# A change to a kernel

A Trainium2 kernel in Tile. Each change is traced through the code before it is run; then its result is given, and at the end why.

## The inputs

From the reference program:

~~~python
D_MODEL = 1024
BATCH = 1
SEQ = 256
DEPTH = 2
GRID_W = 64
CTX_LEN = 256
N_MOD = 9
D_FF = 2816
GLA_HEADS = 4
GLA_DK = 64
GLA_DV = 128
GLA_GATE_RANK = 16
GLA_TAU = 16.0
GLA_CHUNK = 64
FOURIER_GROUPS = 4
FOURIER_CH = 128
MLA_HEADS = 8
MLA_NOPE = 64
MLA_ROPE = 32
MLA_V = 64
MLA_Q_RANK = 384
MLA_KV_RANK = 256
ROPE_BASE = 10000.0
Q_BLOCK = 128
N_BRANCH = 3
BRANCH_W = 512
EPS = 1e-6
IN_SPLIT = (
    ('gla_q', GLA_HEADS * GLA_DK),
    ('gla_k', GLA_HEADS * GLA_DK),
    ('gla_v', GLA_HEADS * GLA_DV),
    ('gla_g', GLA_HEADS * GLA_DV),
    ('gla_a_f', GLA_GATE_RANK),
    ('gla_a_b', GLA_GATE_RANK),
    ('fourier', FOURIER_GROUPS * FOURIER_CH),
    ('mla_cq', MLA_Q_RANK),
    ('mla_ckv', MLA_KV_RANK),
    ('mla_kr', MLA_ROPE),
    ('gates', N_BRANCH * D_MODEL),
)
D_IN = sum(s for _, s in IN_SPLIT)
kernel_name = 'hybrid_gla_fnet_mla_macaron'
_drawn_inputs = setup_inputs
def setup_inputs(seed: int = 0) -> dict:
    key = jax.random.key(seed)
    ks = jax.random.split(key, 21)
    L, D = DEPTH, D_MODEL
    def nrm(k, shape, scale=1.0):
        return scale * jax.random.normal(k, shape, jnp.float32)
    return {
        'x': nrm(ks[0], (BATCH, SEQ, D)),
        'c': nrm(ks[1], (BATCH, D)),
        'ctx': nrm(ks[2], (BATCH, CTX_LEN, D)),
        'c_ctx': nrm(ks[3], (D,)),
        'w_mod': nrm(ks[4], (L, D, N_MOD * D), 0.5 * D ** -0.5),
        'b_mod': nrm(ks[5], (L, N_MOD * D), 0.01),
        'norm_pre': 1.0 + nrm(ks[6], (L, 3, D), 0.02),
        'norm_post': 1.0 + nrm(ks[7], (L, 3, D), 0.02),
        'ffn_w_gate': nrm(ks[8], (L, 2, D, D_FF), D ** -0.5),
        'ffn_w_up': nrm(ks[9], (L, 2, D, D_FF), D ** -0.5),
        'ffn_w_down': nrm(ks[10], (L, 2, D_FF, D), D_FF ** -0.5),
        'w_in': nrm(ks[11], (L, D, D_IN), D ** -0.5),
        'gla_w_decay': nrm(ks[12], (L, 2, GLA_GATE_RANK, GLA_HEADS * GLA_DK), GLA_GATE_RANK ** -0.5),
        'gla_b_decay': nrm(ks[13], (L, 2, GLA_HEADS * GLA_DK), 0.01),
        'gla_norm': 1.0 + nrm(ks[14], (L, GLA_DV), 0.02),
        'mla_q_norm': 1.0 + nrm(ks[15], (L, MLA_Q_RANK), 0.02),
        'mla_w_uq': nrm(ks[16], (L, MLA_Q_RANK, MLA_HEADS * (MLA_NOPE + MLA_ROPE)), MLA_Q_RANK ** -0.5),
        'mla_kv_norm': 1.0 + nrm(ks[17], (L, MLA_KV_RANK), 0.02),
        'mla_w_ukv': nrm(ks[18], (L, MLA_KV_RANK, MLA_HEADS * (MLA_NOPE + MLA_V)), MLA_KV_RANK ** -0.5),
        'w_branch': nrm(ks[19], (L, N_BRANCH, BRANCH_W, D), BRANCH_W ** -0.5),
        'w_out': nrm(ks[20], (L, D, D), D ** -0.5),
    }
def setup_inputs(seed=0):
    import zlib
    import numpy as np
    out = dict(_drawn_inputs(seed))
    spreads = {}
    factors = {'b_mod': 2.719,
     'norm_pre': 3.586,
     'norm_post': 5.411,
     'gla_b_decay': 8.0,
     'gla_norm': 8.0,
     'mla_q_norm': 8.0,
     'mla_kv_norm': 8.0}
    for name, (base, spread) in spreads.items():
        noise = np.random.default_rng([zlib.crc32(name.encode()), seed]).standard_normal(out[name].shape)
        drawn = base * np.exp(spread * noise) if base else spread * noise
        out[name] = jnp.asarray(drawn.astype(out[name].dtype))
    for name, factor in factors.items():
        out[name] = (out[name] * factor).astype(out[name].dtype)
    return out
~~~

## The kernel

This version passes the check below. Parts that the changes do not touch are left out, as marked.

~~~python
from contextlib import ExitStack
import numpy as np
import concourse.bass as bass
import concourse.tile as tile
from concourse import mybir
F32 = mybir.dt.float32
F32R = mybir.dt.float32r
U32 = mybir.dt.uint32
AF = mybir.ActivationFunctionType
ALU = mybir.AluOpType
AX = mybir.AxisListType
PSUM = bass.MemoryType.PSUM
L = 2
D = 1024
NT = 8
FM = 22
M0 = 3
EPS = 1e-6
TAU = 1.0 / 16.0
SM = 96.0 ** -0.5
UNIT = 1024
SUB = 512
RAW_BUFS = 4
FIRST_BUFS = 4
C_BUFS = 37
SUB_AHEAD = 8, 9
PER = 5
PER_ATT = 4
HOLD_D, HOLD_O = 6, 8
V_PRE, V_POST, V_BMOD, V_GLAN, V_QN, V_KVN, V_BDEC, NV = 0, 48, 96, 240, 242, 248, 252, 260
C_ID, C_ONE, C_R, C_MASK, C_MH, C_32, NC_ = 0, 128, 256, 384, 544, 548, 549
X_, K_, V_, G_, CKV_, CQ_, FO_, GA_ = 0, 1, 5, 9, 13, 15, 18, 22
ORDER = ((0, 1, 2), (1, 0, 3))
SEAM = {mybir.EngineType.PE, mybir.EngineType.DVE, mybir.EngineType.Activation, mybir.EngineType.Pool}
DFT = (0, 128, 256, 385, 512, 641)
N_DFT = DFT[-1]
class _Nil:
    def __getattr__(self, _):
        return self
    def __call__(self, *a, **k):
        return self
    def __getitem__(self, _):
        return self
    def __enter__(self):
        return self
    def __exit__(self, *a):
        return False
class Stream:
    def __init__(self, k, order=None):
        self.k, self.order, self.dry = k, order, order is None
        self.seen = []
        self.cur = None
        if self.dry:
            return
        self.subs = []
        self.unit_subs = []
        for u, (key, n, raw) in enumerate(order):
            ids = []
            if raw:
                ids.append(len(self.subs))
                self.subs.append((u, 0, n, True))
            else:
                h = n if n <= SUB else ((n // 128 + 1) // 2) * 128
                for o in range(0, n, h):
                    ids.append(len(self.subs))
                    self.subs.append((u, o, min(h, n - o), False))
            self.unit_subs.append(ids)
        self.dma = 0
        self.held = [], []
        self.raw_t = {}
        self.left = [len(s) for s in self.unit_subs]
        self.done_units = 0
        self.split = 0
        self.parts = {}
        self.u = -1
        self.s = -1
    def _done(self, u):
        self.left[u] -= 1
        if self.left[u] == 0:
            self.raw_t.pop(u)
    def load(self):
        k = self.k
        if self.dry:
            return
        key, n, _ = self.order[self.dma]
        first = key[0] == "wm0"
        t = k.c([n], f"raw{self.dma}") if first else k.raw_p.tile([128, n], F32, tag="raw", name=f"raw{self.dma}")
        self.held[first].append(self.dma)
        k.nc.sync.dma_start(t, k.src(key))
        self.raw_t[self.dma] = t
        self.dma += 1
    def pump(self):
        k, nc = self.k, self.k.nc
        moved = True
        while moved:
            moved = False
            while self.dma < len(self.order):
                first = self.order[self.dma][0][0] == "wm0"
                n = FIRST_BUFS if first else RAW_BUFS
                if len(self.held[first]) >= n and self.left[self.held[first][-n]]:
                    break
                self.load()
                moved = True
            while self.split < len(self.subs):
                u, o, n, raw = self.subs[self.split]
                if raw:
                    self.split += 1
                    moved = True
                    continue
                if self.split > self.s + k.ahead or u >= self.dma:
                    break
                t = k.c([2, n], f"w{self.split}", F32R)
                hi, lo = t[:, 0, :], t[:, 1, :]
                w = self.raw_t[u][:, o:o + n]
                nc.scalar.copy(hi, w)
                nc.vector.tensor_tensor(lo, w, hi.bitcast(F32), ALU.subtract)
                self.parts[self.split] = (hi, lo, n)
                self._done(u)
                self.split += 1
                moved = True
    def unit(self, key, n, raw=False):
        if self.dry:
            self.seen.append((key, n, raw))
            return _Nil()
        self.u += 1
        assert self.order[self.u] == (key, n, raw), (self.order[self.u], key, n)
        self.cur = None
        if raw:
            self.s += 1
            self.pump()
            return self.raw_t[self.u]
        self.pos = SUB
        self.cur = (None, None, 0)
    def raw_done(self):
        if not self.dry:
            self._done(self.u)
    def next(self, n=128):
        if self.dry:
            return _Nil(), _Nil()
        hi, lo, size = self.cur
        if hi is None or self.pos >= size:
            if self.cur[0] is not None:
                self.parts.pop(self.s)
            self.s += 1
            self.pump()
            hi, lo, size = self.cur = self.parts[self.s]
            self.pos = 0
        p = self.pos
        self.pos += n
        assert self.pos <= size
        return hi[:, p:p + n], lo[:, p:p + n]
class K:
    def __init__(self, nc, tc, io, order=None):
        self.nc, self.tc, self.io = nc, tc, io
        self.dry = order is None
        self.W = Stream(self, order)
    def src(self, key):
        name, idx, a, b = key
        ap = self.io[name][idx]
        return ap if a is None else ap[:, a:b]
    def pools(self, ctx):
        P = lambda **k: ctx.enter_context(self.tc.tile_pool(**k))
        self.const = P(name="const", bufs=1)
        self.raw_p = P(name="raw", bufs=RAW_BUFS)
        self.c_p = P(name="c", bufs=C_BUFS)
        self.f_p = P(name="f", bufs=3)
        self.s_p = P(name="s", bufs=7)
        self.t_p = P(name="t", bufs=3)
        self.v_p = P(name="v", bufs=6)
        self.dram_p = P(name="rows", bufs=2, space=bass.MemoryType.DRAM)
        self.mm_p = P(name="mm", bufs=3, space=PSUM)
        self.aux_p = P(name="aux", bufs=5, space=PSUM)
    def c(self, shape, name, dt=F32):
        return self.c_p.tile([128] + list(shape), dt, tag="c", name=name)
    def rows(self, n, name, dt=F32):
        ts = [self.c([min(2, n - j), 512], f"{name}{j}", dt) for j in range(0, n, 2)]
        return [ts[j // 2][:, j % 2, :] for j in range(n)]
    def split_rows(self, n, name):
        return [self.rows(n, name + w, F32R) for w in "hl"]
    def s(self, name, shape=(512,), dt=F32):
        return self.s_p.tile([128] + list(shape), dt, tag="s", name=name)
    def f(self, name, shape):
        return self.f_p.tile([128] + list(shape), F32, tag="f", name=name)
    def t(self, name, n=256):
        return self.t_p.tile([128, n], F32, tag="t", name=name)
    def v(self, name, n):
        return self.v_p.tile([128, n], F32, tag=f"v{n}", name=name)
    def mm(self, name):
        return self.mm_p.tile([128, 512], F32, tag="mm", name=name)
    def aux(self, name, shape=(512,)):
        return self.aux_p.tile([128] + list(shape), F32, tag="aux", name=name)
    def setup(self):
        nc, c = self.nc, self.const
        self.cond = c.tile([128, NT, 32], F32, name="cond")
        self.cst = c.tile([128, NC_], F32, name="cst")
        self.vec = c.tile([128, NV], F32, name="vec")
        self.wdec = c.tile([64, 2, 256], F32, name="wdec")
        self.x = c.tile([128, 4, D], F32, name="x")
        self.sink = c.tile([128, D], F32, name="sink")
        nc.scalar.dma_start(self.cond, self.io["cond"])
        for j in range(4):
            nc.sync.dma_start(self.x[:, j, :], self.io["x"][j])
        nc.scalar.dma_start(self.cst, self.io["cst"])
        nc.scalar.dma_start(self.vec, self.io["vec"])
        nc.scalar.activation(self.cond, self.cond, AF.Silu)
        self.ident = self.cst[:, C_ID:C_ID + 128]
        self.ones = self.cst[:, C_ONE:C_ONE + 128]
        self.modv = [[None] * 9 for _ in range(L)]
    def setup_late(self):
        nc = self.nc
        nc.scalar.dma_start(self.wdec, self.io["wdec"])
        self.gnh = self.const.tile([128, L], F32, name="gnh")
        nc.vector.tensor_scalar(self.gnh, self.vec[:, V_GLAN:V_GLAN + L], 0.5, None, ALU.mult)
        self.cond_rows()
    def cond_rows(self):
        nc = self.nc
        self.cbc = [self.c([1024], f"cbc{r}") for r in range(2)]
        for r in range(2):
            nc.scalar.dma_start(self.cbc[r], self.io["crow"][r:r + 1, :].broadcast_to([128, 1024]))
            nc.scalar.activation(self.cbc[r], self.cbc[r], AF.Silu)
        self.junk = self.c([1024], "junk")
    def mod_finish(self, l, i, m, ts=slice(0, NT)):
        nc = self.nc
        n = ts.stop - ts.start
        o = V_BMOD + (l * 9 + i) * NT
        mt = m[:, ts, :]
        vb = lambda o: self.vec[:, o + ts.start:o + ts.stop].unsqueeze(2).broadcast_to([128, n, 2])
        nc.vector.tensor_tensor(mt, mt, vb(o), ALU.add)
        which, part = divmod(i, 3)
        g = (l * 3 + which) * NT
        if part == 1:
            nc.vector.scalar_tensor_tensor(mt, mt, 1.0, vb(V_PRE + g), ALU.add, ALU.mult)
        elif part == 2:
            nc.vector.scalar_tensor_tensor(mt, mt, 1.0 if which == 1 else 0.5, vb(V_POST + g), ALU.mult, ALU.mult)
    def mod_tile(self, name):
        m = self.const.tile([128, 32], F32, name=name)
        self.nc.gpsimd.memset(m, 0.0)
        return m, m.rearrange("p (r t) -> p t r", r=2)[:, 0:NT, :]
    def mod_chunk(self, l, i):
        nc = self.nc
        whole, m = self.mod_tile(f"m{l}_{i}")
        rs = [1] if l == L - 1 and i > 4 else [0, 1]
        for t in range(NT):
            w = self.W.unit(("wmod", (l, i, t), None, None), 1024, raw=True)
            for r in rs:
                nc.vector.scalar_tensor_tensor(w if r else self.junk, w, 1.0, self.cbc[r], ALU.mult, ALU.mult,
                                               accum_out=m[:, t, r:r + 1])
            self.W.raw_done()
            if t < NT - 1:
                yield
        self.mod_finish(l, i, m)
        self.modv[l][i] = m
        if i % 3 == 2:
            rows = self.dram_p.tile([32, 128], F32, tag="rows", name=f"rows{l}_{i}")
            tr = self.t("rowt", 32)
            nc.vector.transpose(tr, whole)
            nc.sync.dma_start(rows.rearrange("c (b q) -> b c q", q=32), tr)
            self.rows_of[l, i] = rows
    def gate_rows(self, l, i, rs):
        rows = self.rows_of[l, i]
        out = {}
        for r in rs:
            out[r] = self.c([D], f"gr{r}")
            row = rows[16 * r:16 * r + NT, :].rearrange("t q -> (t q)").unsqueeze(0)
            self.nc.sync.dma_start(out[r], row.broadcast_to([128, D]))
        return out
    def first_mod(self, t, m2, ps):
        nc = self.nc
        ps = ps[:, 64 * t:64 * t + 64]
        for u in range(2):
            w = self.W.unit(("wm0", (t, u), None, None), 1024, raw=True)
            for k4 in range(4):
                kt = 4 * u + k4
                for g in range(4):
                    o = 256 * k4 + 64 * g
                    nc.tensor.matmul(ps[32 * g:32 * g + 32, :], lhsT=self.cond[:, kt, :], rhs=w[:, o:o + 64],
                                     start=kt == 0, stop=kt == NT - 1)
            self.W.raw_done()
        tr = self.t("modt", 64)
        nc.vector.transpose(tr, ps)
        tr = tr.rearrange("p (a r) -> p a r", r=32)
        for a in range(2):
            nc.vector.tensor_copy(m2[a][:, t, :], tr[:, a, 0:2])
            self.mod_finish(0, a, m2[a], slice(t, t + 1))
    def start(self):
        nc = self.nc
        self.new_h("h00")
        mps = self.aux("mod")
        m2 = [self.mod_tile(f"m0_{a}")[1] for a in range(2)]
        self.modv[0][0:2] = m2
        ss, v, r = self.v("xs", 4), self.v("xv", 4), self.v("xr", 4)
        for j in range(4):
            xj = self.x[:, j, :]
            if j % 2:
                nc.vector.scalar_tensor_tensor(self.c([D], "xsq"), xj, 1.0 / D, xj, ALU.mult, ALU.mult, accum_out=ss[:, j:j + 1])
            else:
                nc.scalar.activation(self.sink, xj, AF.Square, scale=D ** -0.5, accum_out=ss[:, j:j + 1])
        nc.vector.tensor_scalar(v, ss, EPS, None, ALU.add)
        nc.gpsimd.tensor_tensor(r, v, self.cst[:, C_MH:C_MH + 4], ALU.pow)
        self.first_mod(0, m2, mps)
        nt = [self.c([2, 512], f"nt{u}") for u in range(4)]
        for hf in range(2):
            ns = []
            for j in (2 * hf, 2 * hf + 1):
                ns.append(self.c([D], f"n{j}"))
                if j % 2:
                    nc.vector.tensor_scalar(ns[-1], self.x[:, j, :], r[:, j:j + 1], None, ALU.mult)
                else:
                    nc.scalar.activation(ns[-1], self.x[:, j, :], AF.Copy, scale=r[:, j:j + 1])
            for u, p in enumerate(self.turned(ns)):
                (nc.scalar.copy if u % 2 else nc.vector.tensor_copy)(nt[u][:, :, 256 * hf:256 * hf + 256], p)
        pg = [self.mm("pg") for _ in range(M0)]
        pu = [self.aux("pu") for _ in range(M0)]
        for t in range(NT):
            if t:
                self.first_mod(t, m2, mps)
            for hf in range(2):
                self.pre_tile(0, 0, hf, t, nt[t // 2][:, t % 2, 256 * hf:256 * hf + 256])
            self.W.unit(("wgu0", (t,), None, None), M0 * 256)
            for m in range(M0):
                for p in (pg[m], pu[m]):
                    hi, lo = self.W.next()
                    self.acc(p, hi, lo, self.hi[t], self.lo[t], t == 0, t == NT - 1)
            if t == 3:
                self.setup_late()
        return list(zip(pg, pu))
    def rstd(self, sqs, invd, name):
        return self.rstd_of(self.sums(sqs, name), invd, name)
    def sums(self, sqs, name, n=256):
        nc = self.nc
        cps = self.aux(name + "c")
        for c in range(n // 128):
            for i, sq in enumerate(sqs):
                nc.tensor.matmul(cps[:, c:c + 1], lhsT=sq[:, 128 * c:128 * c + 128], rhs=self.ones[:, 0:1],
                                 start=i == 0, stop=i == len(sqs) - 1)
        return cps[:, 0:n // 128]
    def rstd_of(self, sums, invd, name):
        nc = self.nc
        nb = sums.shape[1] if not self.dry else 0
        v = self.v(name + "v", nb)
        nc.vector.tensor_scalar(v, sums, invd, EPS, ALU.mult, ALU.add)
        r = self.v(name + "r", nb)
        nc.gpsimd.tensor_tensor(r, v, self.cst[:, C_MH:C_MH + nb], ALU.pow)
        bc = self.aux(name + "b")
        for c in range(nb):
            nc.tensor.matmul(bc[:, 128 * c:128 * c + 128], lhsT=r[:, c:c + 1].broadcast_to([128, 128]), rhs=self.ident,
                             start=True, stop=True)
        return bc[:, 0:128 * nb]
    def new_h(self, name):
        self.hi, self.lo = self.split_rows(NT, name)
    def turned(self, ns):
        out = [self.aux("pt", (2, 256)) for _ in range(4)]
        for j, n in enumerate(ns):
            self.turn_tile(out, j, n)
        return out
    def turn_tile(self, out, j, n):
        for t in range(NT):
            self.nc.tensor.transpose(out[t // 2][:, t % 2, 128 * j:128 * j + 128], n[:, 128 * t:128 * t + 128], self.ident)
    def pre_tile(self, l, which, hf, t, n):
        nc = self.nc
        sl = slice(256 * hf, 256 * hf + 256)
        A, B = self.modv[l][3 * which + 1][:, t, hf:hf + 1], self.modv[l][3 * which][:, t, hf:hf + 1]
        tmp = self.t("pnt")
        hi, lo = self.hi[t][:, sl], self.lo[t][:, sl]
        nc.scalar.activation(hi, n, AF.Identity, bias=B, scale=A)
        if t % 2 == 0:
            nc.vector.tensor_scalar(tmp, n, A, B, ALU.mult, ALU.add)
            nc.vector.tensor_tensor(lo, tmp, hi.bitcast(F32), ALU.subtract)
        else:
            nc.scalar.activation(tmp, n, AF.Identity, bias=B, scale=A)
            nc.gpsimd.tensor_tensor(lo, tmp, hi.bitcast(F32), ALU.subtract)
    def mean_eps(self, sa, sb):
        v = self.v("nv", 1)
        self.nc.vector.scalar_tensor_tensor(v, sa, EPS, sb, ALU.add, ALU.add)
        return v
    def root(self, v):
        r = self.v("nr", 1)
        self.nc.gpsimd.tensor_tensor(r, v, self.cst[:, C_MH:C_MH + 1], ALU.pow)
        return r
    def residual(self, j, r, out):
        nc = self.nc
        sx = self.v("sx", 2)
        for h in range(2):
            sl = slice(512 * h, 512 * h + 512)
            xj = self.x[:, j, sl]
            nc.vector.scalar_tensor_tensor(xj, self.y[j][:, sl], r, xj, ALU.mult, ALU.add)
            if out:
                nc.sync.dma_start(self.io["out"][j - 2][:, sl], xj)
            else:
                nc.scalar.activation(self.sink[:, sl], xj, AF.Square, scale=D ** -0.5, accum_out=sx[:, h:h + 1])
        return sx
    def normed_x(self, j, r):
        n = self.c([D], f"n{j}")
        self.nc.vector.tensor_scalar(n, self.x[:, j, :], r, None, ALU.mult)
        return n
    def acc(self, ps, hi, lo, rhi, rlo, first, last):
        nc = self.nc
        nc.tensor.matmul(ps, lhsT=hi, rhs=rhi, start=first, stop=False)
        nc.tensor.matmul(ps, lhsT=lo, rhs=rhi, start=False, stop=False)
        nc.tensor.matmul(ps, lhsT=hi, rhs=rlo, start=False, stop=last)
    def dense(self, key, rhi, rlo, t0, name):
        ps = self.mm(name)
        nk = len(rhi)
        self.W.unit(key, nk * 128)
        for kt in range(nk):
            hi, lo = self.W.next()
            self.acc(ps[:, t0:512], hi, lo, rhi[kt][:, t0:512], rlo[kt][:, t0:512], kt == 0, kt == nk - 1)
        return ps
    def dense_pair(self, keys, t0, names):
        if t0:
            self.late()
            return [self.dense(k, self.hi, self.lo, t0, n) for k, n in zip(keys, names)]
        out, blocks = [], []
        for key, n in zip(keys, names):
            self.W.unit(key, 1024)
            blocks.append([self.W.next() for _ in range(NT)])
            out.append((self.aux if len(out) > 2 else self.mm)(n))
        for hf in range(2):
            sl = slice(256 * hf, 256 * hf + 256)
            for kt in range(NT):
                for ps, bl in zip(out, blocks):
                    hi, lo = bl[kt]
                    self.acc(ps[:, sl], hi, lo, self.hi[kt][:, sl], self.lo[kt][:, sl], kt == 0, kt == NT - 1)
                if hf == 0 and kt == NT - 4:
                    self.late()
        return out
    def halves(self, t0):
        return range(t0 // 256, 2)
    def down(self, key, ahi, alo, t0, gate, name, nxt, hold):
        nc = self.nc
        n = len(ahi)
        tiles = range(t0 // 128, 4)
        y = self.y = {j: self.c([D], f"{name}y{j}") for j in tiles}
        ss = {j: self.v(f"ss{j}", 2) for j in tiles}
        g = None
        def mul(ps, kt, w, j):
            sl = slice(128 * j, 128 * j + 128)
            hi, lo = ahi[kt][:, sl], alo[kt][:, sl]
            nc.tensor.matmul(ps, lhsT=hi, rhs=w[0], start=kt == 0, stop=False)
            nc.tensor.matmul(ps, lhsT=hi, rhs=w[1], start=False, stop=False)
            nc.tensor.matmul(ps, lhsT=lo, rhs=w[0], start=False, stop=kt == n - 1)
        def evac(ps, j, h):
            sl = slice(512 * h, 512 * h + 512)
            nc.scalar.activation(self.sink[:, sl], ps, AF.Square, scale=D ** -0.5, accum_out=ss[j][:, h:h + 1])
            nc.vector.tensor_tensor(y[j][:, sl], ps, g[j // 2][:, sl], ALU.mult)
        for h in range(2):
            ps = {j: (self.mm if h and j < 3 else self.aux)(name) for j in tiles}
            held = []
            for kt in range(n):
                if kt % 2 == 0:
                    self.W.unit(key(h, kt // 2), 1024)
                w = self.W.next(512)
                if h and kt >= n - hold:
                    held.append((kt, w))
                else:
                    for j in tiles:
                        mul(ps[j], kt, w, j)
                if g is None and kt == 1:
                    g = self.gate_rows(*gate, self.halves(t0))
                if kt % 2:
                    yield
            if h == 0:
                for j in tiles:
                    evac(ps[j], j, h)
        if nxt:
            self.new_h(f"h{nxt[0]}{nxt[1]}")
        with self.tc.manual_schedule(engines=SEAM):
            self.seam(list(tiles), held, ps, mul, evac, ss, nxt)
    def seam(self, tiles, held, ps, mul, evac, ss, nxt):
        full, last = len(tiles) == 4, tiles[-1]
        ns, sx = {}, {}
        turned = [self.aux("pt", (2, 256)) for _ in range(4)] if full and nxt else None
        def half(hf, banks, ts=range(NT)):
            for t in ts:
                self.pre_tile(*nxt, hf, t, banks[t // 2][:, t % 2, :])
        def close(j):
            ns[j] = self.normed_x(j, self.root(self.mean_eps(sx[j][:, 0:1], sx[j][:, 1:2])))
        for j in tiles:
            for i, (kt, w) in enumerate(held):
                if turned and j == last and i == 2 * len(held) // 3:
                    self.turn_tile(turned, 1, ns[1])
                mul(ps[j], kt, w, j)
            if turned and j == last:
                half(0, turned, range(2))
            evac(ps[j], j, 1)
            if nxt and j > tiles[0]:
                close(j - 1)
            r = self.root(self.mean_eps(ss[j][:, 0:1], ss[j][:, 1:2]))
            if turned and j == last:
                half(0, turned, range(2, 4))
            sx[j] = self.residual(j, r, nxt is None)
            if turned and j == last - 1:
                self.turn_tile(turned, 0, ns[0])
        if nxt:
            if turned:
                half(0, turned, range(4, 6))
            close(last)
            if turned:
                half(0, turned, range(6, NT))
            self.late = lambda: half(1, self.turned([ns[2], ns[3]]))
    def ffn(self, l, i, t0, nxt):
        nc = self.nc
        ahi, alo = [], []
        pend = None
        def epi(m, pg, pu):
            sg = self.s("sg")
            nc.scalar.activation(sg[:, t0:512], pg[:, t0:512], AF.Silu)
            nc.vector.tensor_tensor(sg[:, t0:512], sg[:, t0:512], pu[:, t0:512], ALU.mult)
            if m % 2 == 0:
                self.at = self.split_rows(2, f"a{m}")
            h, lo = self.at[0][m % 2], self.at[1][m % 2]
            nc.scalar.copy(h[:, t0:512], sg[:, t0:512])
            nc.vector.tensor_tensor(lo[:, t0:512], sg[:, t0:512], h[:, t0:512].bitcast(F32), ALU.subtract)
            ahi.append(h)
            alo.append(lo)
        key = lambda m, w: ("wgu", (l, i, m, w), None, None)
        if (l, i) == (0, 0):
            ps = self.start()
            self.mods = [self.mod_chunk(a, b) for a in range(L) for b in range(9) if (a, b) > (0, 1)]
        else:
            if self.mods:
                self.cond_rows()
            ps = []
            for m in range(0, 2, 2):
                ms = range(2)
                p = self.dense_pair([key(m_, w) for m_ in ms for w in range(2)], t0, ["pg", "pu"] * len(ms))
                ps += [(p[j], p[j + 1]) for j in range(0, len(p), 2)]
        for m, p in enumerate(ps):
            epi(m, *p)
        for m in range(len(ps), FM):
            pg = self.dense(key(m, 0), self.hi, self.lo, t0, "pg")
            yield
            pu = self.dense(key(m, 1), self.hi, self.lo, t0, "pu")
            epi(m, pg, pu)
            yield
        yield from self.down(lambda h, u: ("wd", (l, i, h, u), None, None), ahi, alo, t0, (l, 6 * i + 2), "d", nxt, HOLD_D)
    def mixer(self, l, ctx_out, nxt):
        nc = self.nc
        t0 = 0 if ctx_out else 256
        self.two = ctx_out
        W = self.W
        tabq = self.c([2, 512], "tabq")
        nc.scalar.dma_start(tabq, self.io["tabq"])
        def zin(idx, tt, name):
            return self.dense(("win", (l, idx), None, None), self.hi, self.lo, tt, name)
# ... lines 546 to 548 left out
        zr = self.s("zr")
        nc.vector.tensor_tensor(zr[64:128, :], zx[64:128, :], tabq[64:128, 0, :], ALU.mult)
        ps = self.aux("rk")
        nc.tensor.matmul(ps, lhsT=self.cst[64:128, C_R:C_R + 128], rhs=zr[64:128, :], start=True, stop=True)
        rk = self.s("rks")
        nc.scalar.copy(rk, ps)
# ... lines 555 to 557 left out
        for j in range(2):
# ... lines 559 to 561 left out
            ps = zin(K_ + 1 + 2 * j, t0, "zq")
            nc.scalar.activation(kq[j][1][:, t0:512], ps[:, t0:512], AF.Copy, scale=0.125)
            yield
        vt = self.rows(4, "vt")
        pv = [self.aux(f"v{c}") for c in range(4)]
        for u in range(4):
            W.unit(("win", (l, V_ + u), None, None), 1024)
            for j in range(2):
                kt = 2 * u + j
                hi, lo = W.next(512)
                for c in range(4):
                    sl = slice(128 * c, 128 * c + 128)
                    nc.tensor.matmul(pv[c], lhsT=self.hi[kt][:, sl], rhs=hi, start=kt == 0, stop=False)
                    nc.tensor.matmul(pv[c], lhsT=self.hi[kt][:, sl], rhs=lo, start=False, stop=False)
                    nc.tensor.matmul(pv[c], lhsT=self.lo[kt][:, sl], rhs=hi, start=False, stop=kt == NT - 1)
            yield
        for c in range(4):
# ... lines 579 to 581 left out
        for pr in range(2):
            sg = self.c([2, 512], "sgl")
            for j in range(2):
                ps = zin(G_ + 2 * pr + j, t0, "zg")
                th = self.s("th")
                nc.scalar.activation(th[:, t0:512], ps[:, t0:512], AF.Tanh, scale=0.5)
                nc.vector.scalar_tensor_tensor(sg[:, j, t0:512], th[:, t0:512], 1.0, ps[:, t0:512], ALU.add, ALU.mult)
                yield
            glas.append(self.gla(l, t0, pr, dec[pr], kq[pr], vt, sg, ya))
        for g in glas:
            self.add_chain(g)
        def normed(idx, n, tt, nv, name):
            z = self.rows(n, name + "z")
            accq = None
            for j in range(n):
                ps = zin(idx + j, tt, name)
                nc.scalar.copy(z[j][:, tt:512], ps[:, tt:512])
                sq = self.s(name + "q")
                nc.scalar.activation(sq[:, tt:512], ps[:, tt:512], AF.Square)
                if accq is None:
                    accq = sq
                else:
                    nc.gpsimd.tensor_tensor(accq[:, tt:512], accq[:, tt:512], sq[:, tt:512], ALU.add)
                yield
            rows = self.rows(2 * n, name, F32R)
            out = [rows[:n], rows[n:]]
            for hf in self.halves(tt):
                sl = slice(256 * hf, 256 * hf + 256)
                bc = self.rstd([accq[:, sl]], 1.0 / (128 * n), name)
                for j in range(n):
                    tmp = self.t(name + "t")
                    nc.vector.scalar_tensor_tensor(tmp, z[j][:, sl], self.vec[:, nv + j:nv + j + 1], bc, ALU.mult, ALU.mult)
                    nc.scalar.copy(out[0][j][:, sl], tmp)
                    nc.vector.tensor_tensor(out[1][j][:, sl], tmp, out[0][j][:, sl].bitcast(F32), ALU.subtract)
            self.ret = out
        yield from normed(CKV_, 2, 0, V_KVN + 2 * l, "ckv")
# ... lines 618 to 628 left out
        def keys(p):
            W.unit(("wukn", (l,), 256 * p, 256 * p + 256), 256)
            ps = self.mm("kn")
            for kt in range(2):
                hi, lo = W.next()
                self.acc(ps, hi, lo, ckv[0][kt], ckv[1][kt], kt == 0, kt == 1)
            hi, lo = self.split_rows(2, f"kk{p}")
            for j in range(2):
                a, b = slice(64 * j, 64 * j + 64), slice(64 - 64 * j, 128 - 64 * j)
                nc.scalar.copy(hi[j][a, :], ps[a, :])
                nc.vector.tensor_tensor(lo[j][a, :], ps[a, :], hi[j][a, :].bitcast(F32), ALU.subtract)
                nc.scalar.copy(hi[j][b, :], rk[b, :])
                nc.gpsimd.tensor_tensor(lo[j][b, :], rk[b, :], hi[j][b, :].bitcast(F32), ALU.subtract)
            return hi, lo
        vm = self.rows(4, "vm")
        W.unit(("wukv", (l,), None, None), 1024)
        pv = [self.aux(f"vm{c}") for c in range(4)]
        for kt in range(2):
            hi, lo = W.next(512)
            for c in range(4):
                sl = slice(128 * c, 128 * c + 128)
                nc.tensor.matmul(pv[c], lhsT=ckv[0][kt][:, sl], rhs=hi, start=kt == 0, stop=False)
                nc.tensor.matmul(pv[c], lhsT=ckv[0][kt][:, sl], rhs=lo, start=False, stop=False)
                nc.tensor.matmul(pv[c], lhsT=ckv[1][kt][:, sl], rhs=hi, start=False, stop=kt == 1)
        for c in range(4):
            (nc.scalar.copy if c % 2 else nc.vector.tensor_copy)(vm[c], pv[c])
        yield
        yc = [[], []]
        def attention():
            pend = None
            for p in range(4):
                kk = keys(p)
                yield
                qhi, qlo = self.split_rows(2, "q")
                for hh in range(2):
                    ps = self.dense(("wuq", (l, 2 * p + hh), None, None), cq[0], cq[1], t0, "uq")
                    q, hi = self.s("qs")[:, t0:512], qhi[hh][:, t0:512]
                    nc.vector.tensor_tensor(q, ps[:, t0:512], tabq[:, hh, t0:512], ALU.mult)
                    nc.scalar.copy(hi, q)
                    nc.vector.tensor_tensor(qlo[hh][:, t0:512], q, hi.bitcast(F32), ALU.subtract)
                    yield
                for hf in self.halves(t0):
                    for qt in range(2):
                        prs = []
                        for hh in range(2):
                            prs.append(self.scores(hf, qt, (qhi[hh], qlo[hh]), (kk[0][hh], kk[1][hh])))
                            if hh and pend:
                                self.values(*pend, vm, yc)
                            yield
# ... lines 678 to 685 left out
        def gate(b, m):
            ps = zin(GA_ + 8 * b + m, t0, "ga")
            x = self.s("tg")[:, t0:512]
            nc.scalar.activation(x, ps[:, t0:512], AF.Tanh, scale=0.5)
            return x
        def branch(b, m, x):
            ps = self.mm("br")
            for kt in range(4):
                if kt == 0 and b != 1:
                    W.unit(("wbr", (l, m), 512 * b, 1024 if b == 0 else 1536), 1024 if b == 0 else 512)
                hi, lo = W.next()
                self.acc(ps[:, t0:512], hi, lo, ys[b][0][kt][:, t0:512], ys[b][1][kt][:, t0:512], kt == 0, kt == 3)
            nc.vector.scalar_tensor_tensor(x, x, 1.0, ps[:, t0:512], ALU.add, ALU.mult)
# ... lines 699 to 764 left out
    def gla(self, l, t0, pr, dec, kq, vt, sg, ya):
# ... lines 766 to 802 left out
        sl = slice(t0, 512)
        big = [self.aux(f"big{hh}")[:, 0:n].rearrange("p (c t) -> p c t", t=128) for hh in range(2)]
        A = self.c([2, nch, 128], "A")
        dm = self.s("dm", (2, nch, 32))
        for lv, B in enumerate((64, 32, 16, 8, 4, 2, 1, 0)):
# ... lines 808 to 830 left out
            if B >= 16:
                M = max(B, 32)
# ... lines 833 to 902 left out
    def fourier(self, t0, zf, yb):
# ... lines 904 to 907 left out
        for g2 in range(2):
# ... lines 909 to 911 left out
            for hf in self.halves(t0):
                sl = slice(256 * hf, 256 * hf + 256)
                x = zf[g2][:, :, sl]
                X = self.f("fX", (2, 2, 128))
# ... lines 916 to 924 left out
                P = self.f("fP", (2, 2, 128))
# ... lines 926 to 943 left out
                yield
    def scores(self, hf, qt, q, kk):
        nc = self.nc
        n = 256 + 256 * hf
# ... lines 948 to 958 left out
        return pr
    def values(self, p, hf, qt, prs, vm, yc):
        nc = self.nc
        nk = 2 + 2 * hf
# ... lines 963 to 988 left out
    def add_chain(self, g):
        self.chains.append(g)
    def drain(self, g):
        if g in self.chains:
            for _ in g:
                pass
            self.chains.remove(g)
    def run(self, main, mods=True):
        self.per = PER
        for _ in main:
# ... lines 999 to 1009 left out
    def program(self):
# ... lines 1011 to 1016 left out
        for n, (l, which) in enumerate(phases):
# ... lines 1018 to 1023 left out
            else:
                self.run(self.ffn(l, which // 2, t0, nxt))
def emit(nc, tc, io):
    k = K(_Nil(), _Nil(), _Nil())
    k.pools(_Nil())
    k.program()
    order = k.W.seen
    with ExitStack() as ctx:
        k = K(nc, tc, io, order)
        k.pools(ctx)
        k.program()
# ... lines 1035 to 1042 left out
    for j, B in enumerate((4, 2, 1)):
# ... lines 1044 to 1066 left out
def _blocks(w, cols):
    k = w.shape[0] // 128
    return np.ascontiguousarray(w[:, cols].reshape(k, 128, -1, 128).transpose(2, 1, 0, 3)).reshape(-1, 128, k * 128)
def _perm():
    j = np.arange(32)
    return j // 16 * 16 + (j % 16 + 8) % 16
# ... lines 1073 to 1138 left out
def kernel(**inputs):
    import concourse.bacc as _bacc
    from concourse.bass_utils import run_bass_kernel_spmd as _run
    arrays = layouts({k: np.asarray(v) for k, v in inputs.items()})
    nc = _bacc.Bacc("TRN2", target_bir_lowering=False, num_devices=1, dynamic_dma_scratch_size=1024)
    io = {k: nc.dram_tensor(k, v.shape, mybir.dt.from_np(v.dtype), kind="ExternalInput").ap() for k, v in arrays.items()}
    io["out"] = nc.dram_tensor("out", (2, 128, D), F32, kind="ExternalOutput").ap()
    with tile.TileContext(nc) as tc:
        emit(nc, tc, io)
    r = _run(nc, [arrays], core_ids=[0])
    y = r.results[0]["out"]
    return np.ascontiguousarray(y).reshape(1, 256, D)
~~~

## The check

Each version is built for the chip and then run in the instruction-level simulator with its race detector on. The run must end, and the outputs must be finite and agree with the reference within bounds. A version can fail by a data race, a semaphore race, a deadlock, NaN or inf, wrong values, a read of memory that it has not written, or a refusal by the build. The simulator fills memory that was never written with NaN and refuses most reads of bytes that still belong to an earlier tile. Tile gives a tile its slot at its first write; tiles of one tag take their slots in the order in which the code first writes them, while other ready work may be reordered; a deadlock over slots is found when the kernel is built.

## Change 1, to the kernel above

~~~diff
--- before.py
+++ after.py
@@ -50,6 +50,7 @@
         self.k, self.order, self.dry = k, order, order is None
         self.seen = []
         self.cur = None
+        self.lazy = False
         if self.dry:
             return
         self.subs = []
@@ -91,6 +92,8 @@
         self.dma += 1
     def pump(self):
         k, nc = self.k, self.k.nc
+        if self.dry:
+            return
         moved = True
         while moved:
             moved = False
@@ -142,7 +145,8 @@
             if self.cur[0] is not None:
                 self.parts.pop(self.s)
             self.s += 1
-            self.pump()
+            if not self.lazy or self.s not in self.parts:
+                self.pump()
             hi, lo, size = self.cur = self.parts[self.s]
             self.pos = 0
         p = self.pos
@@ -195,11 +199,12 @@
         self.cst = c.tile([128, NC_], F32, name="cst")
         self.vec = c.tile([128, NV], F32, name="vec")
         self.wdec = c.tile([64, 2, 256], F32, name="wdec")
-        self.x = c.tile([128, 4, D], F32, name="x")
-        self.sink = c.tile([128, D], F32, name="sink")
+        self.x = c.tile([128, 4, D + 1], F32, name="x")
+        self.sink = c.tile([128, D + 1], F32, name="sink")
+        nc.gpsimd.memset(self.x[:, :, D:D + 1], (D * EPS) ** 0.5)
         nc.scalar.dma_start(self.cond, self.io["cond"])
         for j in range(4):
-            nc.sync.dma_start(self.x[:, j, :], self.io["x"][j])
+            nc.sync.dma_start(self.x[:, j, 0:D], self.io["x"][j])
         nc.scalar.dma_start(self.cst, self.io["cst"])
         nc.scalar.dma_start(self.vec, self.io["vec"])
         nc.scalar.activation(self.cond, self.cond, AF.Silu)
@@ -290,11 +295,11 @@
         self.modv[0][0:2] = m2
         ss, v, r = self.v("xs", 4), self.v("xv", 4), self.v("xr", 4)
         for j in range(4):
-            xj = self.x[:, j, :]
+            xj = self.x[:, j, 0:D]
             if j % 2:
                 nc.vector.scalar_tensor_tensor(self.c([D], "xsq"), xj, 1.0 / D, xj, ALU.mult, ALU.mult, accum_out=ss[:, j:j + 1])
             else:
-                nc.scalar.activation(self.sink, xj, AF.Square, scale=D ** -0.5, accum_out=ss[:, j:j + 1])
+                nc.scalar.activation(self.sink[:, 0:D], xj, AF.Square, scale=D ** -0.5, accum_out=ss[:, j:j + 1])
         nc.vector.tensor_scalar(v, ss, EPS, None, ALU.add)
         nc.gpsimd.tensor_tensor(r, v, self.cst[:, C_MH:C_MH + 4], ALU.pow)
         self.first_mod(0, m2, mps)
@@ -304,10 +309,10 @@
             for j in (2 * hf, 2 * hf + 1):
                 ns.append(self.c([D], f"n{j}"))
                 if j % 2:
-                    nc.vector.tensor_scalar(ns[-1], self.x[:, j, :], r[:, j:j + 1], None, ALU.mult)
+                    nc.vector.tensor_scalar(ns[-1], self.x[:, j, 0:D], r[:, j:j + 1], None, ALU.mult)
                 else:
-                    nc.scalar.activation(ns[-1], self.x[:, j, :], AF.Copy, scale=r[:, j:j + 1])
-            for u, p in enumerate(self.turned(ns)):
+                    nc.scalar.activation(ns[-1], self.x[:, j, 0:D], AF.Copy, scale=r[:, j:j + 1])
+            for u, p in enumerate(self.turned(self.banks(), list(enumerate(ns)))):
                 (nc.scalar.copy if u % 2 else nc.vector.tensor_copy)(nt[u][:, :, 256 * hf:256 * hf + 256], p)
         pg = [self.mm("pg") for _ in range(M0)]
         pu = [self.aux("pu") for _ in range(M0)]
@@ -347,15 +352,28 @@
                              start=True, stop=True)
         return bc[:, 0:128 * nb]
     def new_h(self, name):
-        self.hi, self.lo = self.split_rows(NT, name)
-    def turned(self, ns):
-        out = [self.aux("pt", (2, 256)) for _ in range(4)]
-        for j, n in enumerate(ns):
-            self.turn_tile(out, j, n)
+        self.h2 = [[self.c([2, 512], f"{name}{j}{w}", F32R) for j in range(NT // 2)] for w in "hl"]
+        self.hi, self.lo = ([h[t // 2][:, t % 2, :] for t in range(NT)] for h in self.h2)
+    def banks(self):
+        return [self.aux("pt", (2, 256)) for _ in range(4)]
+    def turned(self, out, ns):
+        for t in range(NT):
+            for j, n in ns:
+                self.nc.tensor.transpose(out[t // 2][:, t % 2, 128 * j:128 * j + 128], n[:, 128 * t:128 * t + 128], self.ident)
         return out
-    def turn_tile(self, out, j, n):
-        for t in range(NT):
-            self.nc.tensor.transpose(out[t // 2][:, t % 2, 128 * j:128 * j + 128], n[:, 128 * t:128 * t + 128], self.ident)
+    def pre_pair(self, l, which, hf, u, bank):
+        nc = self.nc
+        sl = slice(256 * hf, 256 * hf + 256)
+        A, B = (self.modv[l][3 * which + a] for a in (1, 0))
+        tmp = self.s("pnt", (2, 256))
+        for w in range(2):
+            t = 2 * u + w
+            nc.scalar.activation(tmp[:, w, :], bank[:, w, :], AF.Identity, bias=B[:, t, hf:hf + 1], scale=A[:, t, hf:hf + 1])
+        def parts():
+            hi, lo = self.h2[0][u][:, :, sl], self.h2[1][u][:, :, sl]
+            nc.vector.tensor_copy(hi, tmp)
+            nc.vector.tensor_tensor(lo, tmp, hi.bitcast(F32), ALU.subtract)
+        return parts
     def pre_tile(self, l, which, hf, t, n):
         nc = self.nc
         sl = slice(256 * hf, 256 * hf + 256)
@@ -377,21 +395,16 @@
         r = self.v("nr", 1)
         self.nc.gpsimd.tensor_tensor(r, v, self.cst[:, C_MH:C_MH + 1], ALU.pow)
         return r
-    def residual(self, j, r, out):
-        nc = self.nc
-        sx = self.v("sx", 2)
-        for h in range(2):
-            sl = slice(512 * h, 512 * h + 512)
-            xj = self.x[:, j, sl]
-            nc.vector.scalar_tensor_tensor(xj, self.y[j][:, sl], r, xj, ALU.mult, ALU.add)
-            if out:
-                nc.sync.dma_start(self.io["out"][j - 2][:, sl], xj)
-            else:
-                nc.scalar.activation(self.sink[:, sl], xj, AF.Square, scale=D ** -0.5, accum_out=sx[:, h:h + 1])
-        return sx
+    def residual(self, j, r):
+        xj = self.x[:, j, 0:D]
+        self.nc.vector.scalar_tensor_tensor(xj, self.y[j], r, xj, ALU.mult, ALU.add)
+    def squares(self, j):
+        sx = self.v("sx", 1)
+        self.nc.scalar.activation(self.sink, self.x[:, j, :], AF.Square, scale=D ** -0.5, accum_out=sx)
+        return self.root(sx)
     def normed_x(self, j, r):
         n = self.c([D], f"n{j}")
-        self.nc.vector.tensor_scalar(n, self.x[:, j, :], r, None, ALU.mult)
+        self.nc.vector.tensor_scalar(n, self.x[:, j, 0:D], r, None, ALU.mult)
         return n
     def acc(self, ps, hi, lo, rhi, rlo, first, last):
         nc = self.nc
@@ -411,6 +424,7 @@
             self.late()
             return [self.dense(k, self.hi, self.lo, t0, n) for k, n in zip(keys, names)]
         out, blocks = [], []
+        self.W.lazy = True
         for key, n in zip(keys, names):
             self.W.unit(key, 1024)
             blocks.append([self.W.next() for _ in range(NT)])
@@ -421,8 +435,10 @@
                 for ps, bl in zip(out, blocks):
                     hi, lo = bl[kt]
                     self.acc(ps[:, sl], hi, lo, self.hi[kt][:, sl], self.lo[kt][:, sl], kt == 0, kt == NT - 1)
-                if hf == 0 and kt == NT - 4:
+                if hf == 0 and kt == NT - 3:
                     self.late()
+                    self.W.lazy = False
+                    self.W.pump()
         return out
     def halves(self, t0):
         return range(t0 // 256, 2)
@@ -467,37 +483,50 @@
         with self.tc.manual_schedule(engines=SEAM):
             self.seam(list(tiles), held, ps, mul, evac, ss, nxt)
     def seam(self, tiles, held, ps, mul, evac, ss, nxt):
-        full, last = len(tiles) == 4, tiles[-1]
-        ns, sx = {}, {}
-        turned = [self.aux("pt", (2, 256)) for _ in range(4)] if full and nxt else None
-        def half(hf, banks, ts=range(NT)):
-            for t in ts:
-                self.pre_tile(*nxt, hf, t, banks[t // 2][:, t % 2, :])
+        full, first, last = len(tiles) == 4, tiles[0], tiles[-1]
+        ns, rx = {}, {}
+        ahead = full and nxt
+        pts = self.banks() if ahead else None
+        parts = []
+        def pair():
+            u = len(parts)
+            parts.append(self.pre_pair(*nxt, 0, u, pts[u]))
         def close(j):
-            ns[j] = self.normed_x(j, self.root(self.mean_eps(sx[j][:, 0:1], sx[j][:, 1:2])))
+            ns[j] = self.normed_x(j, rx[j])
         for j in tiles:
             for i, (kt, w) in enumerate(held):
-                if turned and j == last and i == 2 * len(held) // 3:
-                    self.turn_tile(turned, 1, ns[1])
+                if ahead and j >= last - 1 and i == len(held) // 2:
+                    t = j - last + 1
+                    self.turned(pts, [(t, ns[t])])
                 mul(ps[j], kt, w, j)
-            if turned and j == last:
-                half(0, turned, range(2))
+            if ahead and j == last:
+                pair()
             evac(ps[j], j, 1)
-            if nxt and j > tiles[0]:
+            r = self.root(self.mean_eps(ss[j][:, 0:1], ss[j][:, 1:2]))
+            if nxt and j > first:
+                if ahead and j == last:
+                    parts[1]()
+                    pair()
                 close(j - 1)
-            r = self.root(self.mean_eps(ss[j][:, 0:1], ss[j][:, 1:2]))
-            if turned and j == last:
-                half(0, turned, range(2, 4))
-            sx[j] = self.residual(j, r, nxt is None)
-            if turned and j == last - 1:
-                self.turn_tile(turned, 0, ns[0])
+            self.residual(j, r)
+            if not nxt:
+                self.nc.sync.dma_start(self.io["out"][j - 2], self.x[:, j, 0:D])
+                continue
+            if ahead and j == last - 1:
+                pair()
+                parts[0]()
+            if ahead and j == last:
+                parts[2]()
+                pair()
+            rx[j] = self.squares(j)
         if nxt:
-            if turned:
-                half(0, turned, range(4, 6))
+            if ahead:
+                parts[3]()
             close(last)
-            if turned:
-                half(0, turned, range(6, NT))
-            self.late = lambda: half(1, self.turned([ns[2], ns[3]]))
+            def late():
+                for u, bank in enumerate(self.turned(self.banks(), [(0, ns[2]), (1, ns[3])])):
+                    self.pre_pair(*nxt, 1, u, bank)()
+            self.late = late
     def ffn(self, l, i, t0, nxt):
         nc = self.nc
         ahi, alo = [], []
~~~

### Trace

1. Hunks in order.
 - `Stream.__init__`: adds flag `lazy`. `pump`: returns at once in the dry pass. `next`: skips `pump` when lazy and the part already exists.
 - `setup`: `x` becomes [128, 4, 1025], `sink` [128, 1025]; a Pool memset fills column 1024 of `x`; the loads go to `0:D`.
 - `start`: slices `x` and `sink` to `0:D`; calls `turned(self.banks(), ...)`.
 - `new_h`: tiles kept in `h2`, with `hi`/`lo` as views. New `banks` (4 aux PSUM tiles "pt"); `turned` loops t outermost; `turn_tile` goes; new `pre_pair` (s-tag tile "pnt").
 - `residual` becomes one 1024-wide operation; new `squares` (v1 tiles) reads all 1025 columns.
 - `dense_pair`: sets `lazy`, runs `late` at kt 5 rather than 4, then pumps.
 - `seam`: reordered transposes, pairs and closes.

2. Stream. In the dry pass `unit` and `next` return before touching state, and the new explicit `self.W.pump()` would reach `self.order`, which is None there; `if self.dry: return` covers it. In the live pass, does lazy lose a part? `if not self.lazy or self.s not in self.parts: self.pump()` pumps whenever the part is missing, exactly as before. Four 512-wide subs are drawn for two 1024 units, all before the matmuls, and `lazy` is cleared inside the `hf == 0 and kt == NT - 3` branch, which is reached once (kt = 5). Nothing is left lazy.

3. The extra column. `nc.gpsimd.memset(self.x[:, :, D:D + 1], (D * EPS) ** 0.5)` writes 4 elements per partition with row pitch 1025. `squares` computes the sum over 1025 entries of (x / 32)^2. The last entry gives D·EPS / 1024 = EPS, so `sx` is mean square plus EPS, and `root` raises it with `C_MH`. That equals the old `mean_eps` path. Loads and residual writes touch `0:D` only, so the column survives. Growth is 16 + 4 bytes per partition before padding, which is small. Pool writes SBUF here, which is allowed.

4. `new_h`. `h2[w][u]` is [128, 2, 512] F32R; `hi[t]` is `h[t // 2][:, t % 2, :]`, the layout that `rows` gave. Allocation is four hi tiles then four lo tiles, also the old order. `pre_pair` writes `h2[0][u][:, :, sl]`, a [128, 2, 256] view matching `tmp`, which is 512 fp32 and fits the s tag's default size. VectorE does copy and subtract from SBUF only; ScalarE reads PSUM. Operands are legal.

5. Small tiles. `sx` moved from the v2 tag to v1. Per j the v1 order is nv, nr (for r), sx, nr (for rx). `rx[j]` is read in `close(j)` after the next nv and nr are written: three v1 tiles span that interval, within 6 slots. The v2 tag now holds only the four `ss`. No slot cycle arises.

6. PSUM slots. For h = 1, `(self.mm if h and j < 3 else self.aux)` gives j = 0, 1, 2 the three mm slots and j = 3 one aux slot. The four "pt" tiles take the other four aux slots: five in all. In the ffn's `down` they are first written by transposes at j = 2, after `ps[3]` got its first write in the kt loop. The slot count holds.

7. `seam` by hand with tiles 0..3, first = 0, last = 3. `self.down` gives four tiles when t0 = 0; `start` normalises all four row tiles for the first ffn and layer 0's `rs` is `[0, 1]`, so the full case with a successor is real (`program` is left out).
 - j = 0: matmuls, `evac`, r, `residual(0)`, `rx[0]`.
 - j = 1: matmuls, `evac`, r, `close(0)` makes `ns[0]`, `residual(1)`, `rx[1]`.
 - j = 2: held has 6 entries, so at i = 3, t = 2 − 3 + 1 = 0 and `self.turned(pts, [(0, ns[0])])` runs. Then `evac`, r, `close(1)` makes `ns[1]`, `residual(2)`, and `if ahead and j == last - 1: pair(); parts[0]()`.
 - j = 3: at i = 3, t = 1 and `self.turned(pts, [(1, ns[1])])` runs; then pairs u = 1, 2, 3 follow.

8. Which columns are in `pts[0]` when the j = 2 `pair()` reads it? `turned` writes `out[t // 2][:, t % 2, 128 * j:128 * j + 128]`; with j = 0 that is columns 0:128 of each of the bank's two 256-column rows. Columns 128:256 come only from the j = 1 call, which the code issues in the next trip, inside the tile-3 matmuls. `pre_pair` reads `bank[:, w, :]` with w = 0 and 1: all 256 columns, so 128 of each 256 have no writer under this tile yet.

9. Can something reorder this into safety? The seam is under `manual_schedule(engines=SEAM)`, with PE and Activation in it, and Tile's dependencies follow program order: the later transposes into columns 128:256 are write-after-read against the activation, so they are held behind it rather than ahead. The old code called `half(0, turned, range(2))` only after both `turn_tile` calls. Here the first pair is one trip early. Pairs 1 to 3 run after both transposes and are complete.

10. What do those bytes hold? The aux tag rotates through five banks used earlier (in the first ffn, "mod", "pt", "pu" and the h = 0 down accumulators). The transposes cover half of the bank's columns, so the rest still belongs to the previous tile of that slot. An fp32 transpose does not fill unnamed columns: as the Trainium skill's PSUM page has it, even clearing bits leaves unwritten data in place. The simulator refuses most reads of bytes belonging to an earlier tile.

11. Later places. `late` uses `self.banks()` and both ns[2], ns[3] before any `pre_pair`, so it is complete. It now runs at kt 5, while hf 1 reads its columns afterwards. The no-`nxt` path stores `self.x[:, j, 0:D]` after `residual`, and is ordered by the tile dependency.

12. Weighing. The early `pair()` is certain on every schedule, in the first full seam, and precedes any comparison of outputs. If stale bytes were let through, wrong values would follow, since half of tiles 0 and 1 for row block 1 would be built from them. The forecast is a refused read of memory not written under its tile.

Verdict before the run: it reads memory that it has not written, or goes out of bounds (chance of passing: 4 in 100).

### Result

The version read memory that it had not written, or went out of bounds.

~~~text
RuntimeError: Attempt to read data for psum tensor pt_3175 (id: 62) accessed memory that's potentially conflicting with
  - d_2404 (line 195, 
~~~

## Trying a fix

Steps 8 to 10 found this. `pt_3175` is the "pt" bank read by the `j == last - 1` pair; `d_2404`, named "d" like the first ffn's down accumulators, is an earlier tile in that slot. The message is cut after "line 195", part of the conflict entry.

~~~diff
--- before.py
+++ after.py
@@ -502,4 +502,6 @@
             if ahead and j == last:
                 pair()
+                parts[0]()
+                pair()
             evac(ps[j], j, 1)
             r = self.root(self.mean_eps(ss[j][:, 0:1], ss[j][:, 1:2]))
@@ -513,7 +515,4 @@
                 self.nc.sync.dma_start(self.io["out"][j - 2], self.x[:, j, 0:D])
                 continue
-            if ahead and j == last - 1:
-                pair()
-                parts[0]()
             if ahead and j == last:
                 parts[2]()
~~~

Pair 0 now follows the transposes of both `ns[0]` and `ns[1]`, so all 256 columns of both rows in `pts[0]` are written before ScalarE reads them. Pair numbers stay 0 to 3, and the "c" tag's first writes keep their order: `ns[1]`, the first `h2` pair, then later tiles. No engine waits on work behind it in the seam. The remaining risk is a fault that the refused read hid, in `late` or the left-out callers. Chance of passing: 88 in 100.

The patched version passed the check.

The patched version was built and simulated without a refused read or a deadlock over slots; it was not run on a chip. The patch cures the fault: pair 0 reads `pts[0]` only after both transposes. It gives up the start of pair 0 and `parts[0]()` in trip j = 2, ahead of the tile-3 matmuls. The two hunks were run together, so neither is proven alone.

## Why change 1 failed

The rule that decides is the check's own: the simulator refuses most reads of bytes that still belong to an earlier tile, and this read by ScalarE is one of them. Before the change, `half(0, turned, range(2))` came after both `turn_tile` calls, in program order. A chip would be harmed too (not run): u = 0 of half 0 is converted once, so 128 of its 256 columns would be built from old PSUM data, which nothing in the printed code repairs.

The trace in hindsight. Step 8 decided it, with the columns that "come only from the j = 1 call"; steps 9 and 10 hold with it.

Two side counts are false. Step 2 has "Four 512-wide subs are drawn for two 1024 units"; in `ffn`, the only caller of `dense_pair` that is printed, the key list has two m and two w, so there are four units and eight 512-wide subs. Step 5 has "The v2 tag now holds only the four `ss`"; `rstd_of` on the 256-wide slices in `normed` has nb = 2, so its two tiles per call use v2 as well.

Step 2 also misdescribes the dry pass: `unit` appends to `self.seen` there, and since `__init__` returns before `self.dma = 0`, an unguarded `pump` would fail on `self.dma` in `while self.dma < len(self.order):` before it reached `self.order`. None of these touches the fault.

Step 7's claim that the full case with a successor occurs leaned on the left-out `program`; the failing run reached it.

To carry over. When a read of a tile filled by several writes is moved earlier in a software pipeline, or one of those writes later, list the bytes each write covers and check that all of those the read takes were written earlier in the program order.
